# A change to a kernel

A Trainium2 kernel in Tile. Each change is traced through the code before it is run; then its result is given, and at the end why.

## The inputs

From the reference program:

~~~python
D_MODEL = 1024
BATCH = 1
SEQ = 512
DEPTH = 2
HEAD_DIM = 64
HEADS_PER_GROUP = 4
GROUP_WIDTH = HEADS_PER_GROUP * HEAD_DIM
N_MIXERS = 4
D_MIX = N_MIXERS * GROUP_WIDTH
MLA_Q_RANK = 192
MLA_KV_RANK = 128
MLA_NOPE_DIM = HEAD_DIM
MLA_ROPE_DIM = 32
MLA_V_DIM = HEAD_DIM
ROPE_THETA = 10000.0
Q_BLOCK = 128
MOBA_BLOCK = 256
MOBA_TOPK = 3
MOBA_Q_CHUNK = 32
CONV_WIDTH = 31
NUM_BUCKETS = 32
MAX_DISTANCE = 1024
NORM_EPS = 1e-6
COLS_MLA = MLA_Q_RANK + MLA_KV_RANK + MLA_ROPE_DIM
COLS_SB = 3 * GROUP_WIDTH
COLS_MOBA = 3 * GROUP_WIDTH
COLS_CONV = 2 * GROUP_WIDTH
COLS_GATE = D_MIX
D_IN_PROJ = COLS_MLA + COLS_SB + COLS_MOBA + COLS_CONV + COLS_GATE
SPLITS = [COLS_MLA, COLS_MLA + COLS_SB, COLS_MLA + COLS_SB + COLS_MOBA,
          COLS_MLA + COLS_SB + COLS_MOBA + COLS_CONV]
kernel_name = "hymba_mla_stickbreak_moba_conformer"
_drawn_inputs = setup_inputs
def setup_inputs(seed: int = 0) -> dict:
    key = jax.random.key(seed)
    ks = jax.random.split(key, 16)
    f32 = jnp.float32
    def nrm(k, shape, fan_in):
        return jax.random.normal(k, shape, f32) * (fan_in ** -0.5)
    def gain(k, shape):
        return 1.0 + 0.05 * jax.random.normal(k, shape, f32)
    return {
        "x": jax.random.normal(ks[0], (BATCH, SEQ, D_MODEL), f32),
        "pre_norm_g": gain(ks[1], (DEPTH, D_MODEL)),
        "w_in": nrm(ks[2], (DEPTH, D_MODEL, D_IN_PROJ), D_MODEL),
        "mla_q_norm_g": gain(ks[3], (DEPTH, MLA_Q_RANK)),
        "mla_w_uq": nrm(ks[4], (DEPTH, MLA_Q_RANK, HEADS_PER_GROUP * (MLA_NOPE_DIM + MLA_ROPE_DIM)), MLA_Q_RANK),
        "mla_kv_norm_g": gain(ks[5], (DEPTH, MLA_KV_RANK)),
        "mla_w_ukv": nrm(ks[6], (DEPTH, MLA_KV_RANK, HEADS_PER_GROUP * (MLA_NOPE_DIM + MLA_V_DIM)), MLA_KV_RANK),
        "rel_bias": 0.2 * jax.random.normal(ks[7], (NUM_BUCKETS, HEADS_PER_GROUP), f32),
        "conv_dw_w": nrm(ks[8], (DEPTH, CONV_WIDTH, GROUP_WIDTH), CONV_WIDTH),
        "conv_dw_b": 0.02 * jax.random.normal(ks[9], (DEPTH, GROUP_WIDTH), f32),
        "conv_ln_g": gain(ks[10], (DEPTH, GROUP_WIDTH)),
        "conv_ln_b": 0.02 * jax.random.normal(ks[11], (DEPTH, GROUP_WIDTH), f32),
        "conv_pw_w": nrm(ks[12], (DEPTH, GROUP_WIDTH, GROUP_WIDTH), GROUP_WIDTH),
        "conv_pw_b": 0.02 * jax.random.normal(ks[13], (DEPTH, GROUP_WIDTH), f32),
        "w_out": nrm(ks[14], (DEPTH, D_MIX, D_MODEL), D_MIX),
        "post_norm_g": gain(ks[15], (DEPTH, D_MODEL)),
    }
def setup_inputs(seed=0):
    import zlib
    import numpy as np
    out = dict(_drawn_inputs(seed))
    spreads = {}
    factors = {'mla_q_norm_g': 6.989,
     'mla_kv_norm_g': 3.938,
     'conv_ln_b': 3.807,
     'conv_dw_b': 2.779,
     'conv_pw_b': 3.793}
    for name, (base, spread) in spreads.items():
        noise = np.random.default_rng([zlib.crc32(name.encode()), seed]).standard_normal(out[name].shape)
        drawn = base * np.exp(spread * noise) if base else spread * noise
        out[name] = __import__('jax').numpy.asarray(drawn.astype(out[name].dtype))
    for name, factor in factors.items():
        out[name] = (out[name] * factor).astype(out[name].dtype)
    return out
~~~

## The kernel

This version passes the check below. Parts that the changes do not touch are left out, as marked.

~~~python
import math
from contextlib import ExitStack
import numpy as np
import concourse.bass as bass
import concourse.tile as tile
from concourse import mybir
from concourse._compat import with_exitstack
F32 = mybir.dt.float32
F32R = mybir.dt.float32r
BF16 = mybir.dt.bfloat16
AF = mybir.ActivationFunctionType
ALU = mybir.AluOpType
AX = mybir.AxisListType
PSUM = bass.MemoryType.PSUM
P = 128
S = 512
D = 1024
NT = S // P
KT = D // P
DEPTH = 2
NH = 4
HD = 64
GW = NH * HD
QR = 192
KVR = 128
RD = 32
CW = 31
NB = 32
MAXD = 1024
EPS = 1e-6
RSD = 1.0 / math.sqrt(D)
NEG = -1.0e30
C_SB = QR + KVR + RD
C_MOBA = C_SB + 3 * GW
C_CONV = C_MOBA + 3 * GW
C_GATE = C_CONV + 2 * GW
CHUNKS = {n: C_SB + i * GW for i, n in enumerate(("vC", "vB", "cg", "ca", "g3", "g0", "m0", "m1", "g2", "b0", "b1", "g1"))}
KORDER = (6, 7, 0, 1, 4, 5, 2, 3)
V_QG = 0
V_KVG = 2
V_DW = 3
V_DWB = V_DW + 2 * CW
V_LNG = V_DWB + 2
V_LNB = V_LNG + 2
V_PWB = V_LNB + 2
V_N = V_PWB + 2
K_ID = 0
K_TAB = 128
K_CK = K_TAB + S
K_SK = K_CK + NT * RD
K_N = K_SK + NT * RD
BW = S + P
NPB = 3 * (NT - 1) + NT
PVSEQ = ((0, 0), (0, 2), (0, 3), (1, 3), (1, 2), (1, 1), (1, 0), (0, 1))
FORDER = ('vC', 'cg', 'ca', 'g0', 'm0', 'm1', 'g2', 'b0', 'g3', 'b1', 'vB', 'g1')
WORDER = FORDER[:1] + ("uq", "ukv") + FORDER[1:-1] + ("pw",) + FORDER[-1:]
FLAST = int(FORDER[-1][1])
AORDER = (('mla', 0), ('mla', 1), ('moba', 0), ('moba', 1), ('sb', 0), ('sb', 1))
LAG = 330
CONV_NS = 205000.0
TAP_LATE = 40
TAP_EARLY = 100
SPARE = 2000.0
XW = (None, ('T1', 1), ('vC', 1), ('vC', 3))
WARM_AT = 9000
BPN = 360.0
FBS = 1
SPARE0 = 1500.0
PR = {'low': 155, 'hs': 50, 'lat': 50, 'ev': 50, 'vev': 60, 'va': 65, 'cq': 40, 'q': 35, 'cn': -40, 'pw': -5, 'pv': 12, 'ys': 85, 'ye': 70, 'xn': 20, 'xs': 10, 'bd': 10, 'pre': 70, 'u0': 0, 'u1': 0, 'u2': 21, 'u3': 1}
BANKS = {"acc": 6, "sc": 2}
ENGINE = {"dvx": "dve", "plm": "pool"}
PORT = ("dvx", "pool")
WT = {'pe': 0.078, 'dve': 0.691, 'act': 0.0, 'pool': 0.094, 'sp': 0.496}
class Buf:
    def __init__(self, ap, tag, idx, at):
        self.ap, self.tag, self.idx, self.at, self.uses, self.also = ap, tag, idx, at, 1, None
class Flow:
    def __init__(self):
        self.clock, self.tasks, self.n, self.table, self.dma, self.ring, self.ev, self.free = {}, [], 0, None, 0.0, 0.0, {}, {}
        self.port = []
    def start(self, q):
        t = max(self.clock.get(ENGINE.get(q[0], q[0]), 0.0), q[2])
        if q[0] in PORT:
            for a, b in self.port:
                if a < t + q[1] and t < b:
                    t = b
        return t
    def spawn(self, prio, gen):
        task = [prio, self.n, gen, None]
        self.n += 1
        self.tasks.append(task)
        self.tasks.sort(key=lambda a: a[:2])
        self.resume(task, None)
    def resume(self, task, v):
        try:
            task[3] = task[2].send(v)
        except StopIteration:
            self.tasks.remove(task)
    def run(self):
        while self.tasks:
# ... lines 101 to 117 left out
            else:
# ... lines 119 to 126 left out
                self.resume(task, (q[0], end + LAG) if isinstance(task[3], list) else end + LAG)
    def wait(self, *names):
        return (yield lambda: max(self.ev[n] for n in names) if all(n in self.ev for n in names) else None)
    def mark(self, name, t):
        self.ev[name] = t
    def landed(self, t, nbytes):
        self.ring = max(self.ring, t) + 460.0
        self.dma = max(self.dma, self.ring + 650.0) + nbytes / BPN
        return self.dma + 1000.0
    def slot(self, *tags):
        def pick():
            c = [(self.free[tag][i][0], tag, i) for tag in tags for i in range(len(self.free[tag]))]
            if not c:
                return None
            _, tag, i = min(c)
            at, idx = self.free[tag].pop(i)
            return tag, idx, at
        return (yield pick)
    def drop(self, buf, t):
        buf.at = max(buf.at, t)
        buf.uses -= 1
        if buf.uses == 0:
            self.free[buf.tag].append((buf.at, buf.idx))
            if buf.also:
                self.drop(buf.also, buf.at)
def pe(n):
    return max(107, 3 + n / 2.255)
def pe32(n):
    return n / 0.6
def act(n):
    return 60 + 0.85 * n
def acta(n):
    return 180 + 0.85 * n
def dve(n):
    return 69 + 1.04 * n
def dve2(n):
    return 130 + 0.52 * n
def pool(n):
    return 150 + 2.1 * n
@with_exitstack
def trunk(ctx, tc, x, pre_g, w_in, w_sm, vecs, w_out, post_g, rel_bias, consts, onehot, out):
    nc = tc.nc
    V, A, G, PE = nc.vector, nc.scalar, nc.gpsimd, nc.tensor
    pEng, aEng, vEng, xEng, gEng, mEng, sEng = "pe", "act", "dve", "dvx", "pool", "plm", "sp"
    fl = Flow()
    spawn, wait, mark, drop = fl.spawn, fl.wait, fl.mark, fl.drop
    cp = ctx.enter_context(tc.tile_pool(name="cp", bufs=1))
    big = ctx.enter_context(tc.tile_pool(name="big", bufs=1))
    ap = ctx.enter_context(tc.tile_pool(name="ap", bufs=1))
    sm = ctx.enter_context(tc.tile_pool(name="sm", bufs=1))
    ps = ctx.enter_context(tc.tile_pool(name="ps", bufs=1, space=PSUM))
    dr = ctx.enter_context(tc.tile_pool(name="dr", bufs=1, space=bass.MemoryType.DRAM))
    RING = {"qk": (S, 12), "v": (NT * 2 * GW, 2), "sg": (S, 4), "yt": (256, 5), "zb": (S + 1, 2), "ob": (S, 2),
            "p": (S, 3), "pt": (NPB * P, 4), "ca": (S, 2), "cx": (CW - 1 + S, 2), "bias": (S, 2),
            "raw": (S, 3), "w": (4 * GW, 6)}
    W1_TAGS = ("sg", "p", "zb", "bias", "ca", "cx")
    for tag, (_, n) in RING.items():
        fl.free[tag] = [(0.0, i) for i in range(n)]
    for tag, n in BANKS.items():
        fl.free[tag] = [(0.0, i) for i in range(n)]
    def take(tag, name, n=None, dt=F32, uses=1):
        tag, idx, at = yield from fl.slot(*((tag,) if isinstance(tag, str) else tag))
        if tag in BANKS:
            t = ps.tile([P, 512], F32, name=name, tag=f"{tag}{idx}", bufs=1)
        else:
            t = ap.tile([P, RING[tag][0]], dt, name=name, tag=f"{tag}_{idx}", bufs=1)
        b = Buf(t if n is None else t[:, :n], tag, idx, at)
        b.uses = uses
        return b
    def small(tag, n=1, bufs=8):
        if n <= 8:
            tag, bufs = "s8", 34
        return sm.tile([P, n], F32, name=tag, tag=tag, bufs=bufs)
    def load(dst, src, ready, nbytes):
        t = yield sEng, 60, ready
        nc.sync.dma_start(dst, src)
        return fl.landed(t, nbytes)
    cst = cp.tile([P, K_N], F32, name="cst")
    ident = cst[:, K_ID : K_ID + P]
    tab = cst[:, K_TAB : K_TAB + S]
    ck = cst[:, K_CK : K_CK + NT * RD].rearrange("p (t r) -> p t r", t=NT)
    sk = cst[:, K_SK : K_SK + NT * RD].rearrange("p (t r) -> p t r", t=NT)
    x1 = dr.tile([S, D], F32, name="x1")
    scratch = dr.tile([P, NH, BW], F32, name="scratch")
    vec = [cp.tile([P, V_N], F32, name=f"vec{l}", tag=f"vec{l}") for l in range(DEPTH)]
    mhalf = cp.tile([P, 8], F32, name="mhalf")
    sqf = cp.tile([P, NT, 3], F32, name="sqf")
    sqb = cp.tile([P, NT, 5], F32, name="sqb")
    sst = [cp.tile([P, NT, 5], F32, name=f"ss{l}", tag=f"ss{l}") for l in range(DEPTH)]
    mask = cp.tile([P, S + 1], F32, name="mask")
    hs = [big.tile([P, KT, S], F32R, name=n, tag=n, bufs=1) for n in ("hH", "hL")]
    ys = [big.tile([P, KT, S], F32R, name=n, tag=n, bufs=1) for n in ("yH", "yL")]
# ... lines 219 to 234 left out
    def first_table():
        w = small("w0")
        t = yield vEng, 70, 0
        V.memset(w, 0.0)
        t = yield aEng, 200, t, "sig"
        A.activation(w, w, AF.Sigmoid)
    def load_consts():
        yield lambda: fl.ev.get("x0")
        t = yield from load(cst[:, :K_TAB], consts[:, :K_TAB], 0, 128 * K_TAB * 4)
        mark("id", t)
        yield from wait("go")
        t = yield from load(cst[:, K_TAB:], consts[:, K_TAB:], 0, 128 * (K_N - K_TAB) * 4)
        mark("cst", t)
        for l in range(DEPTH):
            t = yield from load(vec[l], vecs[l], 0, 128 * V_N * 4)
            mark(("vec", l), t)
    def rsq(ss, n, inv, t):
        v, r = small(f"v{n}", n, 4), small(f"r{n}", n, 6)
        t = yield xEng, 70, t
        V.tensor_scalar(v, ss, inv, EPS, ALU.mult, ALU.add)
        t = yield gEng, 630, t
        G.tensor_tensor(r, v, mhalf[:, :n], ALU.pow)
        return r, t
    def either(n, t):
        busy = any(("cx", l, 0) in fl.ev and ("ca", l, 1) not in fl.ev for l in range(DEPTH))
        e, t = yield [(xEng, dve(n), t, None, None, SPARE0 if ("h", 0, NT - 1) not in fl.ev else SPARE if busy else 300.0), (gEng, pool(n), t, None, None, 0.0)]
        return (V if e == xEng else G), t
    units = {}
    def feeder():
        yield lambda: fl.ev.get("id")
        for key, src, n, nu, nk, w1 in feed:
            for kq in range(nu):
                raw = yield from take(("w", "v") if key == (0, "T1") else "raw", "raw", nk * n)
                src_ = src[:, kq * nk * n : (kq + 1) * nk * n]
                t = yield from load(raw.ap, src_, raw.at, 128 * nk * n * 4)
                mark(("raw", key, kq), (raw, t))
                if key == (0, "vC") and kq == 3:
                    mark("go", t)
    def splitter():
        for key, src, n, nu, nk, w1 in feed:
            for kq in range(nu):
# ... lines 276 to 286 left out
                else:
                    if key[1] == "O3" and kq < 3:
                        b = yield from take("qk", "wH", None, F32R, uses=2)
                        b.also = yield from take("qk", "wL", None, F32R)
                        b.at = max(b.at, b.also.at)
                        wH, wL = [a.rearrange("p (k c) -> p k c", k=2) for a in (b.ap, b.also.ap)]
                    else:
                        b = yield from take("w", "w", None, F32R, uses=2 if nu > 2 else 1)
                        w4 = b.ap.rearrange("p (a k c) -> p a k c", a=2, k=2)
                        wH, wL = w4[:, 0], w4[:, 1]
                    t = yield aEng, act(2 * n) + 30, max(t0, b.at)
                    A.copy(wH, r3)
                    spawn(PR["low"], low_part(key, kq, raw, r3, wH, wL, 2 * n, t, b))
    def low_part(key, i, raw, r3, h, lo, n, t, b):
        e, t = yield from either(n, t)
        e.tensor_tensor(lo, r3, h.bitcast(F32), ALU.subtract)
        drop(raw, t)
        units[key, i] = (h, lo, t, b)
    def unit(key, i):
        return (yield lambda: units.get((key, i)))
    def weight(key, k):
        h, lo, t, b = yield from unit(key, k // 2)
        return h[:, k % 2, :], lo[:, k % 2, :], t, b
    def split(dh, dl, src, n, t, eng=None):
        t = yield aEng, act(n), t
        A.copy(dh, src)
        if eng is gEng:
            e, t = yield from either(n, t)
            e.tensor_tensor(dl, src, dh.bitcast(F32), ALU.subtract)
        else:
            t = yield vEng, dve(n), t
            V.tensor_tensor(dl, src, dh.bitcast(F32), ALU.subtract)
        return t
    def build_bias():
        yield from wait("go")
        rb = small("rb", NH)
        rr = cp.tile([2 * NB, NH], F32R, name="rr")
        raw = yield from take("p", "ohraw")
# ... lines 325 to 329 left out
        t0 = yield xEng, 70, t0
        V.tensor_copy(rr, rb[: 2 * NB, :])
        t0 = yield xEng, 70, t0
        V.tensor_tensor(rr[NB:, :], rb[NB : 2 * NB, :], rr[NB:, :].bitcast(F32), ALU.subtract)
        t1 = yield xEng, dve2(S), max(t1, oh.at)
# ... lines 335 to 355 left out
    def load_bias(h):
        b = yield from take("bias", f"bias{h}")
        t0 = yield from wait("bias")
        src = bass.AP(scratch.tensor, scratch.offset + h * BW + P - 1, [[NH * BW - 1, P], [1, S]])
        b.at = yield from load(b.ap, src, max(t0, b.at), 128 * S * 4)
        return b
    def warm_zero():
        z = yield from take("bias", "warm", 192)
        t = yield mEng, 100, 0
        G.memset(z.ap, 0.0)
        mark("z", (z, t))
    def warm_up():
        z, t = yield lambda: fl.ev.get("z")
        b = yield from take("acc", "warm")
        zb = z.ap.bitcast(BF16)
        while ("h", 0, 0, 0) not in fl.ev or fl.clock[pEng] < fl.ev["h", 0, 0, 0] - 600:
            te = yield pEng, 107 if t > WARM_AT else 213, t
            PE.matmul(b.ap[:, :256], zb[:, :P], zb[:, P : P + 256], start=True, stop=True)
            t = te - LAG
        drop(b, te)
        drop(z, te)
    def gains(l):
        b = yield from take("v", "g2")
        g2 = b.ap.rearrange("p (a d) -> p a d", a=2)
        t = yield from load(g2[:, 0, :], post_g[l : l + 1, :].to_broadcast([P, D]), b.at, P * D * 4)
        if l < DEPTH - 1:
            t = yield from load(g2[:, 1, :], pre_g[l + 1 : l + 2, :].to_broadcast([P, D]), b.at, P * D * 4)
        mark(("g2", l + 1), (b, g2, t))
        b.uses = 1 if l == DEPTH - 1 else 5
    def load_x(l, t):
        b = yield from take("pt", "xt", D)
        b.at = yield from load(b.ap, (x if l == 0 else x1)[t * P : (t + 1) * P, :], b.at, P * D * 4)
        mark(f"x{t}", b.at)
        return b
    def rms(ss, ready):
        s1, r = small("s1"), small("r1")
        t = yield vEng, 75, max(ready)
        V.tensor_reduce(s1, ss, AX.X, ALU.add)
        t = yield gEng, 630, t
        G.tensor_tensor(r, s1, mhalf[:, :1], ALU.pow)
        return r, t
    def square(src, dst, t):
        jk = yield from take("ob", "jk", 256)
        t = yield aEng, acta(256), max(t, jk.at)
        A.activation(jk.ap, src, AF.Square, scale=RSD, accum_out=dst)
        drop(jk, t)
        return t
    def first_gain():
        ones = yield from take("yt", "ones", P)
        t0 = yield vEng, 70, 0
        V.memset(ones.ap[:1, :], 1.0)
        g = yield from take("w", "g0", D)
        g.at = yield from load(g.ap[:1, :], pre_g[0:1, :], 0, 4096)
# ... lines 409 to 416 left out
    def first_boundary(t):
        if t and XW[t]:
            yield from wait(("raw", (0, XW[t][0]), XW[t][1]))
        xt = yield from load_x(0, t)
        jk = yield from take("ob", "jk")
# ... lines 422 to 429 left out
        xt.uses = n
# ... lines 431 to 438 left out
    def h_done(l, t, a, te):
        mark(("h", l, t, a), te)
        if ("h", l, t, 1 - a) in fl.ev:
            mark(("h", l, t), te)
    def boundary(l, t):
        xt, sq = yield lambda: fl.ev.get(("x", l, t))
        r, tr_ = yield from rms(sqb[:, t, :], sq)
        gb, g2, tg = yield lambda: fl.ev.get(("g2", l))
        for a in range(2):
            h = yield from take("ob", "h")
            c = slice(a * 512, a * 512 + 512)
            tt = yield xEng, 663, max(tr_, tg, h.at)
            V.scalar_tensor_tensor(h.ap, xt.ap[:, c], r[:, 0:1], g2[:, 1, c], ALU.mult, ALU.mult)
            yield from flip_h(l, t, a, h, h.ap, tt)
        drop(gb, tt)
        drop(xt, tt)
    def flip_h(l, t, a, h, hp, tt, nb=4):
        tr = yield from take("acc", "tr", nb * P)
        tr3 = tr.ap.rearrange("p (b c) -> p b c", b=nb)
        for b in range(nb):
            tp = yield pEng, 107, max(tt, tr.at)
            PE.transpose(tr3[:, b, :], hp[:, b * P : (b + 1) * P], ident)
        drop(h, tp)
        sl = (slice(None), slice(a * nb, a * nb + nb), slice(t * P, (t + 1) * P))
        spawn(PR["hs"] + (0 if l else FBS) * t, h_split(l, t, a, nb, sl, tr3, tr, tp))
    def h_split(l, t, a, nb, sl, tr3, tr, tp):
        te = yield aEng, act(nb * P), tp
        A.copy(hs[0][sl], tr3)
        mark(("hH", l, t, a), te)
        te = yield vEng, dve(nb * P), te
# ... lines 469 to 476 left out
    def first_latents():
        yield from wait(("hH", 0, 0, 0))
        a = yield from take("acc", "lat")
        o = a.ap[:, :C_SB]
# ... lines 481 to 486 left out
        for n, (k, x_, i) in enumerate(seq):
            th = yield from wait((("hH", "hL")[x_], 0, 0, k // 2))
            wh, wl, tw, b = yield from unit((0, "T1"), k)
            te = yield pEng, pe(C_SB), max(th, tw, a.at)
            PE.matmul(o, hs[x_][:, k, :P], (wh, wl)[i], start=n == 0, stop=n == len(seq) - 1)
        spawn(PR["lat"], latent_norm(0, 0, a, te))
    def tok_mm(o, wf, l, t, r, last):
        tc_ = slice(t * P, (t + 1) * P)
        for k in range(KT):
            th = yield from wait(("h", l, t, k // 4))
            wh, wl, tw, b = yield from wf(k)
            for i, (a, w) in enumerate(((hs[0], wh), (hs[0], wl), (hs[1], wh))):
                te = yield pEng, pe(wh.shape[-1]), max(th, tw, r)
                PE.matmul(o, a[:, k, tc_], w, start=k == 0 and i == 0, stop=k == KT - 1 and i == 2)
            last(k, b, te)
        return te
    def latents(l, t):
        yield from wait(("h", l, t))
        a = yield from take("acc", "lat")
        o = a.ap[:, :C_SB]
        def wf(k):
            return (yield from unit((l, "T1"), k))
        def last(k, b, te):
            if t == NT - 1:
                drop(b[0], te)
                drop(b[1], te)
        te = yield from tok_mm(o, wf, l, t, a.at, last)
        spawn(PR["lat"], latent_norm(l, t, a, te))
    ckv = {}
    def latent_norm(l, t, a, te):
        zb = yield from take("qk", f"ckv{t}", C_SB)
        z = zb.ap
        t0 = yield aEng, act(C_SB), max(te, zb.at)
# ... lines 520 to 522 left out
        jk = yield from take("yt", "jk", QR)
        t1 = yield aEng, acta(QR), max(t0, jk.at)
        A.activation(jk.ap, z[:, :QR], AF.Square, accum_out=ss[:, 0:1], scale=1.0 / math.sqrt(QR))
        t1 = yield aEng, acta(KVR), t0
        A.activation(jk.ap[:, :KVR], z[:, QR + RD :], AF.Square, accum_out=ss[:, 1:2], scale=1.0 / math.sqrt(KVR))
        drop(jk, t1)
        t2 = small("kr", 2 * RD, 2)
        kr = z[:, QR : QR + RD]
        tcs = yield from wait("cst")
        t0 = max(t0, tcs)
        td = yield xEng, 100, t0
        V.tensor_tensor(t2[:, :RD], kr, ck[:, t, :], ALU.mult)
        td = yield xEng, 85, t0
# ... lines 536 to 538 left out
        r, t1 = yield from rsq(ss, 2, 1.0, t1)
# ... lines 540 to 546 left out
        mark(("ckv", l, t), td)
    def feat_chunk(l, c, evac, pre=None):
        key = (l, c)
        for m in range(2):
# ... lines 551 to 554 left out
            for k in range(KT):
                th = yield from wait(*[("h", l, t, k // 4) for t in range(NT)])
                wh, wl, tw, b = yield from weight(key, k)
                for i, (w, h) in enumerate(((wh, hs[0]), (wh, hs[1]), (wl, hs[0]))):
# ... lines 559 to 564 left out
    def v_chunk(l, c):
        yield from wait(("h", l, 0))
        v = yield from take("v", c, None, F32R, uses=4)
        v4 = v.ap.rearrange("p (t h d) -> p t h d", t=NT, h=NH)
        vb[l, c] = (v, v4)
        for u in range(2):
            yield from wait(("h", l, 2 * u, 0))
            a = yield from take("acc", "acc")
            for t in (2 * u, 2 * u + 1):
                def last(k, b, te):
                    if t == NT - 1:
                        drop(b, te)
                te = yield from tok_mm(a.ap[:, (t % 2) * GW : (t % 2 + 1) * GW], lambda k: weight((l, c), k), l, t, max(a.at, v.at), last)
            spawn(PR["vev"], v_evac(l, c, u, a, v4, te))
    def v_evac(l, c, u, a, v4, te):
        o4 = a.ap.rearrange("p (t h d) -> p t h d", t=2, h=NH)
        d4 = v4[:, 2 * u : 2 * u + 2]
        t_ = yield from split(d4[..., :HD], d4[..., HD:], o4, S, te)
        drop(a, t_)
        mark(("v", l, c, 2 * u), t_)
        mark(("v", l, c, 2 * u + 1), t_)
    def mla_prep(l):
        tv = yield from wait(("vec", l), *[("ckv", l, t) for t in range(NT)])
        for t in range(NT):
            ckv[l, t].uses = 3
        cq = []
        for i in range(6):
            cq.append((yield from take(("bias", "sg"), "cq", S, F32 if i == 5 else F32R)))
        for b, n in zip(cq, (NH, NH, NH, 2 + NT, 2 + NT, NH)):
            b.uses = n
        for j, (c0, n, g) in enumerate(((0, P, V_QG), (P, QR + RD - P, V_QG + 1), (QR + RD, KVR, V_KVG))):
            tr = yield from take("acc", "tr")
            tr3 = tr.ap.rearrange("p (b c) -> p b c", b=4)
            for t in range(NT):
                te = yield pEng, 107, max(tv, tr.at)
                PE.transpose(tr3[:n, t, :], ckv[l, t].ap[:, c0 : c0 + n], ident)
                drop(ckv[l, t], te)
            spawn(PR["cq"], cq_evac(l, j, n, g, tr, cq, te))
        c0H, c0L, c1, cvH, cvL = [b.ap for b in cq[:5]]
        def heads(hp):
            tq = yield from wait(*[("cq", l, j) for j in range(3)])
            wh, wl, tw, wb = yield from unit((l, "uq"), hp)
            two = []
            for h in (2 * hp, 2 * hp + 1):
                q = yield from take("qk", f"qT{h}", uses=4)
                k_ = yield from take("qk", f"kT{h}", uses=4)
                qk[l, "mla", h] = (q, k_)
                two.append((h, q, k_))
                spawn(PR["q"], k_rope(l, h, k_, cq[5]))
            for part, evac in ((1, q_rope), (0, q_nope)):
                a = yield from take("acc", "acc")
                cs = slice(part * P, (part + 1) * P)
                mm = ((wh[:, 0, cs], c0H), (wh[:, 0, cs], c0L), (wl[:, 0, cs], c0H), (wh[:, 1, cs], c1), (wl[:, 1, cs], c1))
                for i, (w, c) in enumerate(mm):
                    te = yield pEng, pe(S), max(tq, tw, a.at)
                    PE.matmul(a.ap, w, c, start=i == 0, stop=i == 4)
                for b in cq[:3]:
                    drop(b, te)
                spawn(PR["q"], evac(l, two, a, te))
            drop(wb, te)
            wh, wl, tw, wb = yield from unit((l, "ukv"), 0)
            a = yield from take("acc", "acc")
            cs = slice(hp * P, (hp + 1) * P)
            for i, (w, c) in enumerate(((wh, cvH), (wh, cvL), (wl, cvH))):
                te = yield pEng, pe(S), max(tq, tw, a.at)
                PE.matmul(a.ap, w[:, 0, cs], c, start=i == 0, stop=i == 2)
            drop(cq[3], te)
            drop(cq[4], te)
            for i, h in enumerate((2 * hp, 2 * hp + 1)):
                k_ = qk[l, "mla", h][1]
                t = yield aEng, act(S), max(te, k_.at)
                A.copy(k_.ap[:HD, :], a.ap[i * HD : (i + 1) * HD, :])
                mark(("k", l, h), t)
                yield from ready(l, h)
            drop(a, t)
            if hp:
                drop(wb, te)
        yield from heads(0)
        v = yield from take("v", "vA", None, F32R, uses=4)
        v4 = v.ap.rearrange("p (t h d) -> p t h d", t=NT, h=NH)
        vb[l, "vA"] = (v, v4)
        wh, wl, tw, wb = yield from unit((l, "ukv"), 0)
        for u in range(2):
            a = yield from take("acc", "acc")
# ... lines 649 to 657 left out
    qk = {}
    def cq_evac(l, j, n, g, tr, cq, te):
        bh, bl = ((cq[0], cq[1]), (cq[2], cq[2]), (cq[3], cq[4]))[j]
        if j == 1:
            n = QR - P
            t = yield aEng, act(S), max(te, cq[5].at)
            A.copy(cq[5].ap[n : n + RD, :], tr.ap[n : n + RD])
            mark(("kr", l), t)
        src = tr.ap[:n]
        lo = bl.ap[n:, :] if bl is bh else bl.ap
        t = yield aEng, act(S), max(te, bh.at)
        A.activation(bh.ap[:n, :], src, AF.Copy, scale=vec[l][:n, g : g + 1])
        t = yield vEng, 663, max(t, bl.at)
        V.scalar_tensor_tensor(lo, src, vec[l][:n, g : g + 1], bh.ap[:n, :].bitcast(F32), ALU.mult, ALU.subtract)
        drop(tr, t)
        mark(("cq", l, j), t)
    sc_a = 1.0 / math.sqrt(HD + RD)
    def k_rope(l, h, k_, krb):
        t = yield from wait(("kr", l))
        t = yield from load(k_.ap[HD : HD + RD, :], krb.ap[HD : HD + RD, :], max(t, k_.at), RD * S * 4)
        drop(krb, t)
        mark(("k2", l, h), t)
        yield from ready(l, h)
    def q_nope(l, two, a, te):
        for i, (h, q, k_) in enumerate(two):
            t = yield aEng, act(S), max(te, q.at)
            A.activation(q.ap[:HD, :], a.ap[i * HD : (i + 1) * HD, :], AF.Copy, scale=sc_a)
            mark(("q", l, h), t)
            if i:
                drop(a, t)
            yield from ready(l, h)
    def q_rope(l, two, a, te):
        rt = []
        for i in range(2):
            r = yield from take("p", f"rt{i}", uses=2)
            rows = slice(i * HD, (i + 1) * HD)
            t = yield vEng, dve(S) + 70, max(te, r.at)
            V.tensor_tensor(r.ap[:HD, :], a.ap[rows, :], tab[rows, :], ALU.mult)
            rt.append(r)
        drop(a, t)
        for i, (h, q, k_) in enumerate(two):
            rows = slice(i * RD, (i + 1) * RD)
            e, t1 = yield from either(S, max(t, q.at))
            e.tensor_tensor(q.ap[HD : HD + RD, :], rt[0].ap[rows, :], rt[1].ap[rows, :], ALU.add)
            for r in rt:
                drop(r, t1)
            mark(("q2", l, h), t1)
            yield from ready(l, h)
    def ready(l, h):
        names = [(n, l, h) for n in ("q", "q2", "k", "k2")]
        if all(n in fl.ev for n in names):
            mark(("qk", l, "mla", h), max(fl.ev[n] for n in names))
        return
        yield
    def qk_chunk(l, c):
        kind, hp = ("moba" if c[0] == "m" else "sb"), int(c[1])
        bufs = []
        def pre(m):
            for i in range(2 + 2 * m):
                bufs.append((yield from take("qk", f"{c}{2 * m + i}", None, F32R, uses=4)))
        lo, hi = slice(0, HD), slice(HD, P)
        own = (lo, hi)
        off = (hi, lo)
        def evac(m, a, te):
            x2, kl = bufs[2 * m : 2 * m + 2], bufs[4:]
            s_ = 1.0 if m else 1.0 / math.sqrt(HD)
            tw = []
            for i in range(2):
                ta = yield aEng, act(S), max(te, x2[i].at)
                A.activation(x2[i].ap[own[i], :], a.ap[own[i], :], AF.Copy, scale=s_)
                tw.append(ta)
            for i in range(2):
                dst = kl[i] if m else x2[i]
                t = yield vEng, 663, max(ta, dst.at)
                V.scalar_tensor_tensor(dst.ap[(own if m else off)[i], :], a.ap[own[i], :], s_,
                                       x2[i].ap[own[i], :].bitcast(F32), ALU.mult, ALU.subtract)
                tw.append(t)
            drop(a, t)
            if m:
                for i, (b, tb) in enumerate(zip(x2 + kl, tw)):
                    t = yield from load(b.ap[off[i % 2], :].bitcast(F32), b.ap[own[i % 2], :].bitcast(F32), tb, HD * S * 4)
            mark((c, l, m), t)
            if m:
                for hh in range(2):
                    h = hp * 2 + hh
                    qk[l, kind, h] = (bufs[hh], bufs[2 + hh], kl[hh])
                    mark(("qk", l, kind, h), max(t, fl.ev[c, l, 0]))
        yield from feat_chunk(l, c, evac, pre)
    sg = {}
    def gate_chunk(l, g):
# ... lines 748 to 750 left out
        sg[l, g] = res
        def evac(m, a, te):
            t = yield aEng, act(S), max(te, res[m].at), "sig"
            A.activation(res[m].ap, a.ap, AF.Sigmoid)
            t = yield vEng, dve(S), t
            V.tensor_tensor(res[m].ap, a.ap, res[m].ap, ALU.mult)
            drop(a, t)
            mark(("sg", l, g, m), t)
        yield from feat_chunk(l, f"g{g}", evac)
    cx, ca, xn = {}, {}, {}
    def cg_chunk(l):
        for m in range(2):
# ... lines 763 to 765 left out
            b.at = t
        def evac(m, a, te):
            b = cx[l, m]
            t = yield aEng, act(S), max(te, b.at), "sig"
            A.activation(b.ap[:, CW - 1 :], a.ap, AF.Sigmoid)
            drop(a, t)
            mark(("cg", l, m), t)
        yield from feat_chunk(l, "cg", evac)
    def ca_chunk(l):
        def evac(m, a, te):
            x_ = cx[l, m].ap[:, CW - 1 :]
            tg = yield from wait(("cg", l, m))
            t = yield vEng, dve(S), max(te, tg)
            V.tensor_tensor(x_, a.ap, x_, ALU.mult)
            drop(a, t)
            mark(("cx", l, m), t)
        yield from feat_chunk(l, "ca", evac)
    def taps(l):
        t0 = yield from wait(("vec", l), ("cx", l, 0), ("cx", l, 1))
        vc = vec[l]
        due = fl.ev["h", l, NT - 1] + CONV_NS
# ... lines 787 to 803 left out
    def conv_norm(l):
        t0 = yield from wait(("ca", l, 0), ("ca", l, 1))
        vc = vec[l]
        st, mv = small("st", NT * 6, 1), small("mv", NT * 2, 1)
# ... lines 808 to 834 left out
        cs = []
# ... lines 836 to 865 left out
        wh, wl, tp, wb = yield from unit((l, "pw"), 0)
# ... lines 867 to 877 left out
    def pw_evac(l, m, a, te):
        ts = yield from wait(("sg", l, 3, m))
        g = sg[l, 3][m]
        for u in range(2):
# ... lines 882 to 890 left out
            mark(("y", l, 6 + m, u), t2)
    def y_split(l, g, hp, pr, yt, ty):
        ts = yield from wait(("sg", l, g, hp))
        s = sg[l, g][hp]
        cols = slice(pr * 256, pr * 256 + 256)
        e, t = yield from either(256, max(ts, ty))
        e.tensor_tensor(yt.ap, yt.ap, s.ap[:, cols], ALU.mult)
        drop(s, t)
        k = 2 * g + hp
        t = yield from split(ys[0][:, k, cols], ys[1][:, k, cols], yt.ap, 256, t, gEng)
        drop(yt, t)
        mark(("y", l, k, pr), t)
    GRP = {"mla": 0, "sb": 1, "moba": 2}
    VN = {"mla": "vA", "sb": "vB", "moba": "vC"}
    def attention(l):
        tm = yield from wait("mask")
        for kind, hp in AORDER:
            bias = None
# ... lines 909 to 915 left out
            for hh in range(2):
                h = hp * 2 + hh
                t0 = yield from wait(("qk", l, kind, h))
                pt, st = [], {}
                for _ in range(2):
# ... lines 921 to 924 left out
    def unit_task(l, kind, h, i, pt, bias, t0, st):
        wd = (i + 1) * P
        sc = yield from take("sc", "sc")
        cq = slice(i * P, (i + 1) * P)
# ... lines 929 to 986 left out
        st[i] = t
    def pv_task(l, kind, hp, hh, pt, st, yt):
        t0 = yield lambda: max(st.values()) if len(st) == NT else None
        vn = VN[kind]
        tv = yield from wait(*[("v", l, vn, j) for j in range(NT)])
        pv = yield from take("acc", "pv")
        v, v4 = vb[l, vn]
        te = yield pEng, 1175, max(t0, tv, pv.at)
# ... lines 995 to 1001 left out
        ob = yield from take("ob", "ob")
# ... lines 1003 to 1015 left out
    def out_mm(o, l, q, ki, t, r, first, stop):
        k = KORDER[ki]
        ty = yield from wait(("y", l, k, t // 2))
        wh, wl, tw, b = yield from weight((l, f"O{q}"), ki)
        tc_ = slice(t * P, (t + 1) * P)
        for i, (a, w) in enumerate(((ys[0], wh), (ys[0], wl), (ys[1], wh))):
            te = yield pEng, pe(256), max(ty, tw, r)
            PE.matmul(o, a[:, k, tc_], w, start=first and i == 0, stop=stop and i == 2)
        return te, b
    def out_outer(l, q):
        aa = []
        for u in range(2):
            aa.append((yield from take("acc", "acc")))
        for ki in range(KT):
            for t in range(NT):
                te, b = yield from out_mm(aa[t // 2].ap[:, (t % 2) * 256 : (t % 2 + 1) * 256], l, q, ki, t, aa[t // 2].at,
                                          ki == 0 and t % 2 == 0, ki == KT - 1 and t % 2 == 1)
            drop(b, te)
        for u in range(2):
            spawn(PR["ye"], y_evac(l, q, u, aa[u], te))
    def out_half(l, q, u):
        a = yield from take("acc", "acc")
        for t in (2 * u, 2 * u + 1):
            for ki in range(KT):
                te, b = yield from out_mm(a.ap[:, (t % 2) * 256 : (t % 2 + 1) * 256], l, q, ki, t, a.at, ki == 0, ki == KT - 1)
                if t == NT - 1:
                    drop(b, te)
        spawn(PR["ye"], y_evac(l, q, u, a, te))
# ... lines 1044 to 1046 left out
        t0 = yield aEng, act(S), max(te, y.at)
# ... lines 1048 to 1056 left out
    def out_last(l, t):
        xt = yield from load_x(l, t)
        a = yield from take("acc", "acc", 256)
        for ki in range(KT):
            te, b = yield from out_mm(a.ap, l, 3, ki, t, a.at, ki == 0, ki == KT - 1)
            if t == NT - 1:
                drop(b, te)
        spawn(PR["xn"] - 4 * t * (l == DEPTH - 1), x_new(l, t, a, xt, te))
    def x_new(l, t, a, xt, te):
# ... lines 1066 to 1068 left out
        t1 = yield from square(a.ap, ss[:, t, 3:4], te)
        ty = yield from wait(*[("yr", l, q, t // 2) for q in range(3)])
        r, tr_ = yield from rms(ss[:, t, :], [t1, ty])
        t2 = yield vEng, dve(256), max(t1, yl.at, tg)
# ... lines 1073 to 1076 left out
        t1 = tr_
        last = l == DEPTH - 1
        sq = []
        xt.uses = 1 if last else 2
# ... lines 1081 to 1094 left out
    def x_square(l, t, q, xt, t3, sq):
        ts = yield from square(xt.ap[:, q * 256 : (q + 1) * 256], sqb[:, t, q : q + 1], t3)
        sq.append(ts)
        if len(sq) == 4:
            mark(("x", l, t), (xt, sq))
# ... lines 1100 to 1118 left out
    def layer(l):
# ... lines 1120 to 1122 left out
        def pre():
            if not l:
                yield from first_latents()
            for t in range(int(l == 0), NT):
                yield from latents(l, t)
            yield from mla_prep(l)
        spawn(PR["pre"], pre())
        spawn(0, attention(l))
        spawn(300, filler(l))
        yield from wait(("v", l, "vB", 0))
        yield from gains(l)
    feed = []
    wsl = {"uq": (0, 2), "ukv": (2, 1), "pw": (3, 1)}
    for l in range(DEPTH):
        feed.append(((l, "T1"), w_in[l][:, : KT * C_SB], C_SB, KT // (1 + (l == 0)), 1 + (l == 0), True))
        for c in WORDER:
            if c in wsl:
                u0, n = wsl[c]
                feed.append(((l, c), w_sm[l][:, u0 * 512 : (u0 + n) * 512], GW, n, 2, False))
            else:
                feed.append(((l, c), w_in[l][:, CHUNKS[c] * KT : (CHUNKS[c] + GW) * KT], GW, KT // 2, 2, False))
        for q in range(4):
            feed.append(((l, f"O{q}"), w_out[l][:, q * 256 * KT : (q + 1) * 256 * KT], 256, KT // 2, 2, False))
    def layers():
        for l in range(DEPTH):
            if l:
                yield from wait(("sg", l - 1, FLAST, 1))
            spawn(0, layer(l))
    with tc.manual_schedule(engines=None):
# ... lines 1152 to 1162 left out
def _constants():
# ... lines 1164 to 1167 left out
    cos, sin = np.cos(ang).astype(f), np.sin(ang).astype(f)
    cos2 = np.concatenate([cos, cos], 1)
    sin2 = np.concatenate([-sin, sin], 1)
    c = np.zeros((P, K_N), f)
    c[:, K_ID : K_ID + P] = np.eye(P, dtype=f)
    s = f(1.0 / math.sqrt(HD + RD))
    c[:HD, K_TAB : K_TAB + S] = np.concatenate([cos2.T, cos2.T], 0) * s
    c[HD:, K_TAB : K_TAB + S] = np.concatenate([sin2.T, sin2.T], 0) * s
    c[:, K_CK : K_CK + NT * RD] = cos2.reshape(NT, P, RD).transpose(1, 0, 2).reshape(P, -1)
    c[:, K_SK : K_SK + NT * RD] = sin2.reshape(NT, P, RD).transpose(1, 0, 2).reshape(P, -1)
    n = np.arange(S - 1, -1, -1)
    me = NB // 2
    lg = np.log(np.maximum(n, me).astype(f) / f(me)) / f(math.log(MAXD / me)) * f(NB - me)
    big = np.minimum(me + lg.astype(np.int32), NB - 1)
# ... lines 1182 to 1184 left out
def kernel(x, pre_norm_g, w_in, mla_q_norm_g, mla_w_uq, mla_kv_norm_g, mla_w_ukv, rel_bias,
           conv_dw_w, conv_dw_b, conv_ln_g, conv_ln_b, conv_pw_w, conv_pw_b, w_out, post_norm_g):
    import concourse.bacc as bacc
    from concourse.bass_utils import run_bass_kernel_spmd
    f = np.float32
    arr = lambda a: np.ascontiguousarray(np.asarray(a))
    uq = np.asarray(mla_w_uq).reshape(DEPTH, QR, NH, HD + RD)
    rot = np.concatenate([uq[..., HD + RD // 2 :], uq[..., HD : HD + RD // 2]], -1)
    uq = np.concatenate([a.reshape(DEPTH, QR, 2, -1) for a in (uq[..., :HD], uq[..., HD:], rot)], -1).reshape(DEPTH, QR, NH * P)
    ukv = np.asarray(mla_w_ukv).reshape(DEPTH, KVR, NH, 2, HD).transpose(0, 1, 3, 2, 4).reshape(DEPTH, KVR, 2 * GW)
    uq = np.concatenate([uq, uq[:, P:]], 1).reshape(DEPTH, 2, P, 2, 2 * P).transpose(0, 2, 3, 1, 4)
    pw = np.asarray(conv_pw_w).reshape(DEPTH, 2, P, GW).transpose(0, 2, 1, 3)
    wsm = np.concatenate([a.reshape(DEPTH, P, -1) for a in (uq, ukv, pw)], -1)
    vecs = np.zeros((DEPTH, P, V_N), f)
    qg = np.asarray(mla_q_norm_g)
    vecs[:, :, V_QG] = qg[:, :P]
    vecs[:, : QR - P, V_QG + 1] = qg[:, P:]
    vecs[:, :, V_KVG] = np.asarray(mla_kv_norm_g)
    dw = np.asarray(conv_dw_w).reshape(DEPTH, CW, 2, P)
    vecs[:, :, V_DW : V_DW + 2 * CW] = dw.transpose(0, 3, 2, 1).reshape(DEPTH, P, 2 * CW)
    for c0, a in ((V_DWB, conv_dw_b), (V_LNG, conv_ln_g), (V_LNB, conv_ln_b), (V_PWB, conv_pw_b)):
# ... lines 1206 to 1211 left out
    for n, c0 in (("m", C_MOBA), ("b", C_SB)):
        for hp in range(2):
# ... lines 1214 to 1226 left out
    for name, a in ins.items():
        arrays[f"in_{name}_dram"] = a
        args.append(nc.dram_tensor(f"in_{name}_dram", a.shape, mybir.dt.from_np(a.dtype), kind="ExternalInput").ap())
    o = nc.dram_tensor("out_0_dram", (S, D), F32, kind="ExternalOutput").ap()
# ... lines 1231 to 1235 left out
~~~

## The check

Each version is built for the chip and then run in the instruction-level simulator with its race detector on. The run must end, and the outputs must be finite and agree with the reference within bounds. A version can fail by a data race, a semaphore race, a deadlock, NaN or inf, wrong values, a read of memory that it has not written, or a refusal by the build. The simulator fills memory that was never written with NaN and refuses most reads of bytes that still belong to an earlier tile. Tile gives a tile its slot at its first write; tiles of one tag take their slots in the order in which the code first writes them, while other ready work may be reordered; a deadlock over slots is found when the kernel is built.

## Change 1, to the kernel above

~~~diff
--- before.py
+++ after.py
@@ -46,14 +46,14 @@
 V_N = V_PWB + 2
 K_ID = 0
 K_TAB = 128
-K_CK = K_TAB + S
+K_CK = K_TAB + 2 * S
 K_SK = K_CK + NT * RD
 K_N = K_SK + NT * RD
 BW = S + P
 NPB = 3 * (NT - 1) + NT
 PVSEQ = ((0, 0), (0, 2), (0, 3), (1, 3), (1, 2), (1, 1), (1, 0), (0, 1))
 FORDER = ('vC', 'cg', 'ca', 'g0', 'm0', 'm1', 'g2', 'b0', 'g3', 'b1', 'vB', 'g1')
-WORDER = FORDER[:1] + ("uq", "ukv") + FORDER[1:-1] + ("pw",) + FORDER[-1:]
+WORDER = FORDER[:1] + ("uq", "uq2", "ukv") + FORDER[1:-1] + ("pw",) + FORDER[-1:]
 FLAST = int(FORDER[-1][1])
 AORDER = (('mla', 0), ('mla', 1), ('moba', 0), ('moba', 1), ('sb', 0), ('sb', 1))
 LAG = 330
@@ -176,7 +176,7 @@
     sm = ctx.enter_context(tc.tile_pool(name="sm", bufs=1))
     ps = ctx.enter_context(tc.tile_pool(name="ps", bufs=1, space=PSUM))
     dr = ctx.enter_context(tc.tile_pool(name="dr", bufs=1, space=bass.MemoryType.DRAM))
-    RING = {"qk": (S, 12), "v": (NT * 2 * GW, 2), "sg": (S, 4), "yt": (256, 5), "zb": (S + 1, 2), "ob": (S, 2),
+    RING = {"qk": (S, 12), "v": (NT * 2 * GW, 2), "sg": (S, 4), "yt": (256, 4), "zb": (S + 1, 2), "ob": (S, 2),
             "p": (S, 3), "pt": (NPB * P, 4), "ca": (S, 2), "cx": (CW - 1 + S, 2), "bias": (S, 2),
             "raw": (S, 3), "w": (4 * GW, 6)}
     W1_TAGS = ("sg", "p", "zb", "bias", "ca", "cx")
@@ -195,7 +195,7 @@
         return b
     def small(tag, n=1, bufs=8):
         if n <= 8:
-            tag, bufs = "s8", 34
+            tag, bufs = "s8", 20
         return sm.tile([P, n], F32, name=tag, tag=tag, bufs=bufs)
     def load(dst, src, ready, nbytes):
         t = yield sEng, 60, ready
@@ -203,7 +203,7 @@
         return fl.landed(t, nbytes)
     cst = cp.tile([P, K_N], F32, name="cst")
     ident = cst[:, K_ID : K_ID + P]
-    tab = cst[:, K_TAB : K_TAB + S]
+    tab = [cst[:, K_TAB + i * S : K_TAB + (i + 1) * S] for i in range(2)]
     ck = cst[:, K_CK : K_CK + NT * RD].rearrange("p (t r) -> p t r", t=NT)
     sk = cst[:, K_SK : K_SK + NT * RD].rearrange("p (t r) -> p t r", t=NT)
     x1 = dr.tile([S, D], F32, name="x1")
@@ -292,7 +292,7 @@
                         wH, wL = [a.rearrange("p (k c) -> p k c", k=2) for a in (b.ap, b.also.ap)]
                     else:
                         b = yield from take("w", "w", None, F32R, uses=2 if nu > 2 else 1)
-                        w4 = b.ap.rearrange("p (a k c) -> p a k c", a=2, k=2)
+                        w4 = b.ap[:, : 4 * n].rearrange("p (a k c) -> p a k c", a=2, k=2)
                         wH, wL = w4[:, 0], w4[:, 1]
                     t = yield aEng, act(2 * n) + 30, max(t0, b.at)
                     A.copy(wH, r3)
@@ -526,7 +526,7 @@
         t1 = yield aEng, acta(KVR), t0
         A.activation(jk.ap[:, :KVR], z[:, QR + RD :], AF.Square, accum_out=ss[:, 1:2], scale=1.0 / math.sqrt(KVR))
         drop(jk, t1)
-        t2 = small("kr", 2 * RD, 2)
+        t2 = small("kr", 2 * RD, 1)
         kr = z[:, QR : QR + RD]
         tcs = yield from wait("cst")
         t0 = max(t0, tcs)
@@ -590,7 +590,7 @@
         cq = []
         for i in range(6):
             cq.append((yield from take(("bias", "sg"), "cq", S, F32 if i == 5 else F32R)))
-        for b, n in zip(cq, (NH, NH, NH, 2 + NT, 2 + NT, NH)):
+        for b, n in zip(cq, (3, 3, 3, 2 + NT, 2 + NT, NH)):
             b.uses = n
         for j, (c0, n, g) in enumerate(((0, P, V_QG), (P, QR + RD - P, V_QG + 1), (QR + RD, KVR, V_KVG))):
             tr = yield from take("acc", "tr")
@@ -601,9 +601,22 @@
                 drop(ckv[l, t], te)
             spawn(PR["cq"], cq_evac(l, j, n, g, tr, cq, te))
         c0H, c0L, c1, cvH, cvL = [b.ap for b in cq[:5]]
+        def q_chunk(unit_, part, last):
+            tq = yield from wait(*[("cq", l, j) for j in range(3)])
+            wh, wl, tw, wb = yield from unit((l, unit_), 0)
+            a = yield from take("acc", "acc")
+            cs = slice(part * P, (part + 1) * P)
+            mm = ((wh[:, 0, cs], c0H), (wh[:, 0, cs], c0L), (wl[:, 0, cs], c0H), (wh[:, 1, cs], c1), (wl[:, 1, cs], c1))
+            for i, (w, c) in enumerate(mm):
+                te = yield pEng, pe(S), max(tq, tw, a.at)
+                PE.matmul(a.ap, w, c, start=i == 0, stop=i == 4)
+            for b in cq[:3]:
+                drop(b, te)
+            if last:
+                drop(wb, te)
+            return a, te
         def heads(hp):
             tq = yield from wait(*[("cq", l, j) for j in range(3)])
-            wh, wl, tw, wb = yield from unit((l, "uq"), hp)
             two = []
             for h in (2 * hp, 2 * hp + 1):
                 q = yield from take("qk", f"qT{h}", uses=4)
@@ -611,17 +624,9 @@
                 qk[l, "mla", h] = (q, k_)
                 two.append((h, q, k_))
                 spawn(PR["q"], k_rope(l, h, k_, cq[5]))
-            for part, evac in ((1, q_rope), (0, q_nope)):
-                a = yield from take("acc", "acc")
-                cs = slice(part * P, (part + 1) * P)
-                mm = ((wh[:, 0, cs], c0H), (wh[:, 0, cs], c0L), (wl[:, 0, cs], c0H), (wh[:, 1, cs], c1), (wl[:, 1, cs], c1))
-                for i, (w, c) in enumerate(mm):
-                    te = yield pEng, pe(S), max(tq, tw, a.at)
-                    PE.matmul(a.ap, w, c, start=i == 0, stop=i == 4)
-                for b in cq[:3]:
-                    drop(b, te)
-                spawn(PR["q"], evac(l, two, a, te))
-            drop(wb, te)
+                spawn(PR["q"], q_place(l, h, q))
+            a, te = yield from q_chunk(("uq", "uq2")[hp], 1 - hp, True)
+            spawn(PR["q"], q_nope(l, two, a, te))
             wh, wl, tw, wb = yield from unit((l, "ukv"), 0)
             a = yield from take("acc", "acc")
             cs = slice(hp * P, (hp + 1) * P)
@@ -639,6 +644,8 @@
             drop(a, t)
             if hp:
                 drop(wb, te)
+        a, te = yield from q_chunk("uq", 0, False)
+        spawn(PR["q"], q_rope(l, a, te))
         yield from heads(0)
         v = yield from take("v", "vA", None, F32R, uses=4)
         v4 = v.ap.rearrange("p (t h d) -> p t h d", t=NT, h=NH)
@@ -686,23 +693,31 @@
             if i:
                 drop(a, t)
             yield from ready(l, h)
-    def q_rope(l, two, a, te):
-        rt = []
-        for i in range(2):
-            r = yield from take("p", f"rt{i}", uses=2)
-            rows = slice(i * HD, (i + 1) * HD)
-            t = yield vEng, dve(S) + 70, max(te, r.at)
-            V.tensor_tensor(r.ap[:HD, :], a.ap[rows, :], tab[rows, :], ALU.mult)
-            rt.append(r)
+    def q_rope(l, a, te):
+        raw = yield from take("ob", "rraw")
+        t0 = yield aEng, act(S), max(te, raw.at)
+        A.copy(raw.ap, a.ap)
+        rot = yield from take("p", "rot")
+        hf = RD // 2
+        for i in range(2 * NH):
+            t2 = yield from load(rot.ap[i * hf : (i + 1) * hf, :], raw.ap[(i ^ 1) * hf : ((i ^ 1) + 1) * hf, :], max(t0, rot.at), hf * S * 4)
+        drop(raw, t2)
+        r = yield from take("p", "rope", uses=NH)
+        t = yield vEng, dve(S) + 70, max(te, r.at)
+        V.tensor_tensor(r.ap, a.ap, tab[0], ALU.mult)
         drop(a, t)
-        for i, (h, q, k_) in enumerate(two):
-            rows = slice(i * RD, (i + 1) * RD)
-            e, t1 = yield from either(S, max(t, q.at))
-            e.tensor_tensor(q.ap[HD : HD + RD, :], rt[0].ap[rows, :], rt[1].ap[rows, :], ALU.add)
-            for r in rt:
-                drop(r, t1)
-            mark(("q2", l, h), t1)
-            yield from ready(l, h)
+        e, t2 = yield from either(S, t2)
+        e.tensor_tensor(rot.ap, rot.ap, tab[1], ALU.mult)
+        e, t = yield from either(S, max(t, t2))
+        e.tensor_tensor(r.ap, r.ap, rot.ap, ALU.add)
+        drop(rot, t)
+        mark(("rope", l), (r, t))
+    def q_place(l, h, q):
+        r, t = yield lambda: fl.ev.get(("rope", l))
+        t = yield from load(q.ap[HD : HD + RD, :], r.ap[h * RD : (h + 1) * RD, :], max(t, q.at), RD * S * 4)
+        drop(r, t)
+        mark(("q2", l, h), t)
+        yield from ready(l, h)
     def ready(l, h):
         names = [(n, l, h) for n in ("q", "q2", "k", "k2")]
         if all(n in fl.ev for n in names):
@@ -1132,13 +1147,13 @@
         yield from wait(("v", l, "vB", 0))
         yield from gains(l)
     feed = []
-    wsl = {"uq": (0, 2), "ukv": (2, 1), "pw": (3, 1)}
+    wsl = {"uq": (0, GW), "uq2": (2 * GW, P), "ukv": (2 * GW + 2 * P, GW), "pw": (4 * GW + 2 * P, GW)}
     for l in range(DEPTH):
         feed.append(((l, "T1"), w_in[l][:, : KT * C_SB], C_SB, KT // (1 + (l == 0)), 1 + (l == 0), True))
         for c in WORDER:
             if c in wsl:
-                u0, n = wsl[c]
-                feed.append(((l, c), w_sm[l][:, u0 * 512 : (u0 + n) * 512], GW, n, 2, False))
+                c0, n = wsl[c]
+                feed.append(((l, c), w_sm[l][:, c0 : c0 + 2 * n], n, 1, 2, False))
             else:
                 feed.append(((l, c), w_in[l][:, CHUNKS[c] * KT : (CHUNKS[c] + GW) * KT], GW, KT // 2, 2, False))
         for q in range(4):
@@ -1171,8 +1186,8 @@
     c = np.zeros((P, K_N), f)
     c[:, K_ID : K_ID + P] = np.eye(P, dtype=f)
     s = f(1.0 / math.sqrt(HD + RD))
-    c[:HD, K_TAB : K_TAB + S] = np.concatenate([cos2.T, cos2.T], 0) * s
-    c[HD:, K_TAB : K_TAB + S] = np.concatenate([sin2.T, sin2.T], 0) * s
+    for i, a in enumerate((cos2, sin2)):
+        c[:, K_TAB + i * S : K_TAB + (i + 1) * S] = np.tile(a.T, (NH, 1)) * s
     c[:, K_CK : K_CK + NT * RD] = cos2.reshape(NT, P, RD).transpose(1, 0, 2).reshape(P, -1)
     c[:, K_SK : K_SK + NT * RD] = sin2.reshape(NT, P, RD).transpose(1, 0, 2).reshape(P, -1)
     n = np.arange(S - 1, -1, -1)
@@ -1189,12 +1204,12 @@
     f = np.float32
     arr = lambda a: np.ascontiguousarray(np.asarray(a))
     uq = np.asarray(mla_w_uq).reshape(DEPTH, QR, NH, HD + RD)
-    rot = np.concatenate([uq[..., HD + RD // 2 :], uq[..., HD : HD + RD // 2]], -1)
-    uq = np.concatenate([a.reshape(DEPTH, QR, 2, -1) for a in (uq[..., :HD], uq[..., HD:], rot)], -1).reshape(DEPTH, QR, NH * P)
+    uq = np.concatenate([a.reshape(DEPTH, QR, -1) for a in (uq[..., HD:], uq[..., :HD])], -1)
     ukv = np.asarray(mla_w_ukv).reshape(DEPTH, KVR, NH, 2, HD).transpose(0, 1, 3, 2, 4).reshape(DEPTH, KVR, 2 * GW)
-    uq = np.concatenate([uq, uq[:, P:]], 1).reshape(DEPTH, 2, P, 2, 2 * P).transpose(0, 2, 3, 1, 4)
+    uq = np.concatenate([uq, uq[:, P:]], 1).reshape(DEPTH, 2, P, 3 * P).transpose(0, 2, 1, 3)
+    uq = [uq[..., : 2 * P], uq[..., 2 * P :]]
     pw = np.asarray(conv_pw_w).reshape(DEPTH, 2, P, GW).transpose(0, 2, 1, 3)
-    wsm = np.concatenate([a.reshape(DEPTH, P, -1) for a in (uq, ukv, pw)], -1)
+    wsm = np.concatenate([a.reshape(DEPTH, P, -1) for a in (*uq, ukv, pw)], -1)
     vecs = np.zeros((DEPTH, P, V_N), f)
     qg = np.asarray(mla_q_norm_g)
     vecs[:, :, V_QG] = qg[:, :P]
~~~

### Trace

1. Hunks in order.
   - Constants: `K_CK = K_TAB + 2 * S`, so `cst` grows by 512 fp32 columns (2048 B per partition). `WORDER` gains "uq2".
   - `RING["yt"]` goes from 5 to 4 buffers of 256 columns. Tag "s8" goes from 34 to 20 bufs, and "kr" from 2 to 1.
   - `tab` becomes a list of two [128, 512] slices.
   - Splitter: `w4` is taken from `b.ap[:, : 4 * n]`.
   - `mla_prep`: uses of `cq[0..2]` go from 4 to 3. `q_chunk` is new, and `heads` calls it once.
   - `q_rope` is rewritten for all heads at once, with DMA rotation from an "ob" buffer into a "p" buffer. `q_place` is new and copies rope rows by DMA.
   - `wsl` holds column offsets. `_constants` and the host layout of `uq` change.

2. Host layout. `uq` is (2, 192, 4, 96). `uq[..., HD:]` reshapes to (2,192,128), heads 0..3 by 32 rope columns; `uq[..., :HD]` gives (2,192,256). The concatenation is 384 wide: rope at 0:128, nope of heads 0,1 at 128:256, heads 2,3 at 256:384. Appending `uq[:, P:]` (64 rows) gives 256 rows, and the reshape `(DEPTH, 2, P, 3 * P)` with the transpose gives (2, P, 2, 384). The parts are (…,2,256) and (…,2,128), flattened to 512 and 256 columns. `ukv` is 512 wide and `pw` is 512.
   Offsets: uq 0 to 512; uq2 from 2*GW=512 to 768; ukv from 2*GW+2*P=768 to 1280; pw from 4*GW+2*P=1280 to 1792. Each slice `c0 : c0 + 2 * n` agrees. Whether the array's declared shape follows is in omitted lines, but the printed instantiation uses `a.shape`.

3. Feeder and splitter. The tuple is (n, nu=1, nk=2). `raw` is `nk * n` wide: 512 for uq, 256 for uq2. A "raw" buffer is 512 wide, so both fit. The old uq had nu=2, hence units 0 and 1; the new code asks only for `unit((l, unit_), 0)`. Uses are `2 if nu > 2 else 1`, so 1 here. For uq2 n=128, `4 * n`=512, and the rearrange with a=2, k=2 gives c=128. For n=256, `4 * n`=1024 is the whole buffer. `A.copy(wH, r3)` needs r3 as [P,2,n]; its definition is in the omitted lines 276 to 286 and derives from key sizes there.

4. Are weight drops balanced? uq has uses 1. `q_chunk("uq", 0, False)` keeps it, and `heads(0)` calls `q_chunk("uq", 1, True)`, which drops it. `heads(1)` calls `("uq","uq2")[1]` with part 0 and last True: uq2 dropped once, columns 0:128, which are heads 2 and 3. Part 1 of uq is columns 128:256, nope of heads 0 and 1. Balanced and right.
   `cq[:3]` are dropped by three q_chunk calls, equal to 3. `cq[3], cq[4]` keep 2+NT. `cq[5]` keeps NH, dropped by four `k_rope`.

5. K rows of the second contraction block. c1 holds `cq[2]`, rows 0:64 high and 64:128 low, from `lo = bl.ap[n:, :]`. The weight's second block is rows 128:192 twice. wh and wl against c1 gives all four products, as in the old list. The order of accumulation, start at i=0 and stop at i=4, is one 512-column bank. Sound.

6. `q_nope` reads `a.ap[i * HD : (i + 1) * HD, :]` with i over two heads and writes `q.ap[:HD]`, partitions 0 to 63. The source starts at 0 or 64. Unchanged, and the nope columns are in that order.

7. `q_rope`, arithmetic. a has row h*32+r. `raw` copies it in full. For i in 0..7, rot rows 16i..16i+15 take raw rows 16(i^1). i=0 takes rows 16:32, i=1 takes 0:16, i=6 takes 112:128, i=7 takes 96:112. That is the half swap per head, which the old `rot` columns formed. tab[0] is `np.tile(cos2.T, (4,1)) * s`: cos2 is (512, 32), its transpose (32,512), tiled to (128,512). tab[1] uses sin2 = [-sin, sin], so row r<16 gets -sin times x[r+16], and row r>=16 gets sin times x[r-16]. That is the old combination. Scale s is in both tables.
   The constants K_TAB..K_CK are 128..1152, and both writers and readers use the shifted K_CK. `cst[:, K_TAB:]` is loaded in one DMA.

8. Operand legality. `V.tensor_tensor(r.ap, a.ap, tab[0])` has one PSUM and one SBUF input. `e.tensor_tensor(rot, rot, tab[1])` and `r, r, rot` are all SBUF at start partition 0, on vector or gpsimd, so GpSimd touches no PSUM. The DMA copies are fp32 to fp32 on nc.sync: is any cast? "ob" and "p" default to F32. `q = take("qk", f"qT{h}", uses=4)` shows default F32 too, in both versions, and `load(q.ap[HD:HD+RD], r.ap[...])` is F32 to F32. Nothing casts. `k_rope` does the same on `cq[5]` typed F32.

9. Are the q rows read as F32 only? mla q and k tiles were F32 in the old code, with the q tiles' rows 64:96 written by tensor_tensor. The same rows are now written by DMA, at partitions 64:96, from rows 32h..32h+31. Tile tracks these accesses, so the score matmul waits for them. The reading lines (929 to 986) are left out, but `ready` marks ("qk") only when q, q2, k and k2 exist, so those are issued after the writers.

10. Deadlock by the flow's own buffers. `q_rope` takes "ob" (2 bufs), then "p" twice out of 3. Old code took two "p". New: rot, then r with uses=4, freed after four `q_place`. `q_place` for heads 2 and 3 is spawned in `heads(1)`, so r lives until `heads(1)` has its four "qk" buffers. Can something need "p" before that? Attention's `unit_task` uses "p" presumably; two remain free. `build_bias` takes "p", and W1_TAGS includes "p" for w1 splits; both end on their own.
    Could `heads(1)` be blocked on "qk" while r is held? "qk" has 12: four from `heads(0)`, four more in `heads(1)`, as before. "qk" is also used by ckv (4), released by mla_prep's transposes, and by qk_chunk. The old code took the same numbers in the same order. r adds one of three "p", and heads already waiting need attention progress only through "qk", with two "p" left. Attention's use of "p" per unit is unseen; a unit needing three at once is the only blocking case, and the seen lines show none.
    `raw` in "ob" is dropped after the DMAs with no wait on another task but a "p" slot. The `rot` take while holding "ob": could "p" holders be waiting on "ob"? `pv_task` takes "ob" and has `st` complete by then; the probability units finish before it. Two "ob" exist, so one remains.

11. The shared `a` of q_rope holds one "acc" bank while taking "ob" and "p". Old code held it while taking two "p". Six banks exist, and others finish independently.

12. Slot rule of small tiles: the tiles of "s8" take its 20 buffers in write order. A slot is free again after its holder's last use; Tile releases follow accessors. Does any small tile live over 20 later allocations before its reader is issued? Candidates are `rms` r in `boundary`, held over waits for g2 and "ob", `rsq`'s r, `rb` in `build_bias`, and `x_new`'s r. `boundary` computes r, then waits for ("g2", l); four boundary tasks, each taking s1 and r, make 8. Meanwhile latents take `ss` (via `small`, in omitted lines), v and r per token: 3 × 4 = 12, but later than h. `rsq` uses v{n}, r{n} with n=2, which also fall in s8. `rb` is allocated after "go" and read soon after, with intervening first-layer smalls: first_boundary sums. The attention smalls and some of conv's are in unseen lines. The printed lines show no lifetime that reaches 20. If one did, a cycle over slots could appear at build.

13. "kr" at 1 buffer: t2 is written and read inside one `latent_norm`. Between its yields another token's `latent_norm` may write its own t2. Token 0 writes t2[:, :RD], yields, and writes the other half; if token 1's first write of its new tile is issued before token 0's last read, that write waits for a release which lies later on the same vector queue. Does anything in the code stop that?

14. The tasks are separate spawns at PR["lat"]=50, and the sequence is on xEng, issued by earliest start and priority. Four tokens' latents are about 24 matmuls × pe(352)=159 ns, near 3.8 µs apart. However all wait on `wait("cst")` first: if cst lands late, tokens 0..n are released together. cst's second part is issued after "go", which is the landing of vC's unit 3, before or about when latents finish. With two tasks freed together at equal priority, token 1's first op could be issued before token 0's last use of its t2, so an overlap could follow. Before, two buffers permitted overlap of two.
    Timing: the T1 feed (8 units of 360 KB at 360 B/ns, 1 µs each) and vC's four 256 KB units put "go" near the time vC lands; h for tokens 1 to 3 needs x loads interleaved by XW: token 2 waits on vC unit 1 and token 3 on vC unit 3. So token 3 follows "go", and cst, about 640 KB (1152+256-128 columns), lands roughly 2 to 3 µs after. Tokens 0 and 1, even 2, may therefore all wait at `wait("cst")`. With the old 2 buffers three together would have failed too, so the passing code had at most two overlapping. The larger table moves cst about 0.7 µs later. The order depends on lines 101 to 117 and 536 to 546, which are left out.

15. Weighing. The host layout, rotation, table, drops and offsets close. The lifted rope buffer closes by `drop(r, t)` in `q_place`, uses=NH, and rot by `drop(rot, t)` in `q_rope`. The riskiest is "kr" with one buffer, with "s8" at 20 next; both would show as a slot deadlock at build. The sizes look tuned to free space for the 2 KiB table (1 KiB from yt, 448 B from s8 if padded per 32 B, 256 B from kr, and host padding unseen), and the printed lines do not settle the order in `latent_norm`. A pass is the more likely forecast, with deadlock the main alternative and a space refusal after it.

Verdict before the run: it passes the check (chance of passing: 62 in 100).

### Result

The version deadlocked.

~~~text
DeadlockException: Deadlock detected!
Tile kr_375 (needed by I-394, InstTensorTensor from kernel.py::534) is waiting for a slot of tag 'kr' (without tag= or offset=, a tile's tag is its name) of pool 'sm' (bufs=1); all of that tag's slots are held by kr_313.
If the tiles on a line above must be live at the same time, raise bufs= for their tag or give some of them another tag.
  line 1246, in kernel: with tile.TileContext(nc) as tc:
~~~

## Trying a fix

Steps 13 and 14 found it: kr_375 at line 534 meets kr_313 in the single 'kr' slot of pool 'sm'. The repair must admit one `latent_norm` at a time; a token in `fl.free` costs no SBUF, whereas bufs=2 returns 256 B per partition.

~~~diff
--- before.py
+++ after.py
@@ -181,4 +181,5 @@
             "raw": (S, 3), "w": (4 * GW, 6)}
     W1_TAGS = ("sg", "p", "zb", "bias", "ca", "cx")
+    fl.free["kr"] = [(0.0, 0)]
     for tag, (_, n) in RING.items():
         fl.free[tag] = [(0.0, i) for i in range(n)]
@@ -530,5 +531,6 @@
         kr = z[:, QR : QR + RD]
         tcs = yield from wait("cst")
-        t0 = max(t0, tcs)
+        _, ki, ka = yield from fl.slot("kr")
+        t0 = max(t0, tcs, ka)
         td = yield xEng, 100, t0
         V.tensor_tensor(t2[:, :RD], kr, ck[:, t, :], ALU.mult)
@@ -546,4 +548,5 @@
         ckv[l, t] = zb
         mark(("ckv", l, t), td)
+        fl.free["kr"].append((td, ki))
     def feat_chunk(l, c, evac, pre=None):
         key = (l, c)
~~~

The token is taken after `wait("cst")` and returned at the end, so every access to one `t2` is issued before the next one's first write. Its holder waits for no other latent, so the token closes no circle. The remaining risks are tag 's8' at 20 slots, whose `ss` tiles now live longer, and an unseen early exit or reuse of `ki` in the left-out lines. Chance of passing: 80 in 100.

The patched version passed the check.

The run confirms that with one `latent_norm` admitted at a time the single "kr" slot suffices, and that the build accepts "s8" at 20 and the SBUF total. It does not show that returning the token at the end of the task is the earliest safe point. The patch cures the fault for the check (the patched version was not run on a chip) and gives up interleaving two tokens after "cst".

## Why change 1 failed

Tile gives a tile its slot at its first write, and on an in-order queue that write cannot wait for a release that depends on an instruction behind it. A tag's slots must therefore cover the tiles whose uses are interleaved on that queue. Here the first write of kr_375 was issued while kr_313, the holder of the only slot, still had uses to come; its last uses stand in left-out lines. Before the change two "kr" slots covered the interleaving that the flow produced; no lock or order in the printed code limited it to two.

On a chip. The build stops while the instructions are being ordered, so no program exists and nothing reaches a chip.

The trace in hindsight. Step 13 left its question open, "Does anything in the code stop that?", and step 14 found nothing that did. Step 15 still assumed that the order would be kind: "A pass is the more likely forecast". The printed `yield xEng, 100, t0`, the wait on "cst" and the task switch at each yield already showed that one buffer had no protection.

Step 14 also miscounted the layer 0 T1 feed: `KT // (1 + (l == 0))` gives four units of 360 KB, not eight, so its timing estimate was off. It also took "go" for the landing of vC's unit 3: `mark("go", t)` is reached once that load is issued, with the landing time only as its value, and `load_consts` passes 0 as the ready time of the second constants load.

Step 15 ranked "s8" at 20 as the next risk, though step 12 had found no lifetime that long. The patched version keeps 20 and passes.

To carry over. When a tag's bufs is cut for a tile used across yields by several spawned tasks, count how many tasks can issue their first write before the oldest of them has issued its last use. If nothing keeps that count within bufs, the order that the flow happens to produce decides, and a slot deadlock at build is a real risk.
